# A change to a kernel

A Trainium2 kernel in raw Bass. Each change is traced through the code before it is run; then its result is given, and at the end why.

## The inputs

From the reference program:

~~~python
D_MODEL = 1024
BATCH = 1
SEQ = 512
DEPTH = 2
D_FF = 2816
EPS = 1e-6
ROPE_THETA = 10000.0
Q_BLOCK = 128
N_BRANCH = 3
SB_HEADS = 8
SB_HD = 64
MLA_HEADS = 8
MLA_NOPE = 64
MLA_ROPE = 32
MLA_V = 64
MLA_Q_LORA = 256
MLA_KV_LORA = 128
NSA_HEADS = 8
NSA_GROUPS = 2
NSA_REP = NSA_HEADS // NSA_GROUPS
NSA_HD = 64
CMP_LEN = 32
CMP_STRIDE = 16
CMP_HIDDEN = 128
SLC_LEN = 64
SLC_TOPK = 16
SLC_Q_CHUNK = 64
WIN = 512
FORCE_SCORE = 1e3
NEG_INF = -1e30
SB_W = SB_HEADS * SB_HD
NSA_KV_W = NSA_GROUPS * NSA_HD
IN_SIZES = (SB_W, SB_W, SB_W,
            MLA_Q_LORA, MLA_KV_LORA, MLA_ROPE,
            NSA_HEADS * NSA_HD,
            NSA_KV_W, NSA_KV_W, NSA_KV_W, NSA_KV_W, NSA_KV_W, NSA_KV_W,
            N_BRANCH * NSA_HEADS,
            N_BRANCH * D_MODEL)
N_IN = sum(IN_SIZES)
DEPTH_2 = 1
D_MIX = D_MODEL
GDN_HEADS = 4
GDN_DK = 128
GDN_DV = 128
MLSTM_HEADS = 4
MLSTM_DK = 128
MLSTM_DV = 128
N_DIR = 2
CONV_K = 5
CHUNK = 64
PEER_HEADS = 8
PEER_NKEYS = 128
def setup_inputs(seed=0):
    out = dict(first_inputs(seed))
    for name, value in second_inputs(seed + 1).items():
        if name != "x":
            out[name + "_2"] = value
    return out
def setup_inputs(seed=0):
    import zlib
    import numpy as np
    out = dict(_drawn_inputs(seed))
    spreads = {}
    factors = {'mla_q_norm': 4.257,
     'mla_kv_norm': 3.027,
     'mla_qk_gain_q': 4.301,
     'mla_qk_gain_k': 4.314,
     'nsa_q_gain': 4.6,
     'nsa_k_gain': 4.614,
     'gdn_norm_g_2': 17.104,
     'mlstm_i_bias_2': 31.639,
     'mlstm_norm_g_2': 21.248,
     'norm2_g_2': 9.908,
     'normf_g_2': 7.479}
    for name, (base, spread) in spreads.items():
        noise = np.random.default_rng([zlib.crc32(name.encode()), seed]).standard_normal(out[name].shape)
        drawn = base * np.exp(spread * noise) if base else spread * noise
        out[name] = __import__('jax').numpy.asarray(drawn.astype(out[name].dtype))
    for name, factor in factors.items():
        out[name] = (out[name] * factor).astype(out[name].dtype)
    return out
~~~

## The kernel

This version passes the check below. Parts that the changes do not touch are left out, as marked.

~~~python
from contextlib import ExitStack
import concourse.bass as bass
import numpy as np
from concourse import mybir
F32 = mybir.dt.float32
BF16 = mybir.dt.bfloat16
F32R = mybir.dt.float32r
U32 = mybir.dt.uint32
ALU = mybir.AluOpType
ACT = mybir.ActivationFunctionType
AX = mybir.AxisListType
P = 128
SEQ = 512
TB = SEQ // P
# ... lines 15 to 628 left out
                qk_out(n)
                if n - 1 + QK_SLOTS < QK_STEPS:
                    split_qk(n - 1 + QK_SLOTS)
                if n == 1:
                    split_tok(1)
            for step in range(TOK_STEPS):
                tok_copy(step)
                if step + SLOTS < TOK_STEPS:
                    split_tok(step + SLOTS)
                if step == 1:
                    latents()
                elif step == 2:
                    query_scales()
                    dve.wait_ge(tables_ready, 1)
                    queries(0)
                    queries(1)
                elif step == 3:
                    window_scales()
                    queries(2)
                elif step == 4:
                    queries(3)
        @block.gpsimd
        def _(pool):
            link = chained(pool, pool_chain)
            halves = lambda x: x.rearrange("p t (two c) -> p t two c", two=2)
            def times_gain(to, table, gain, turned):
                c = gain.shape[1]
                if not turned:
                    return nc.gpsimd.tensor_tensor(to, table, spread(gain, TB), ALU.mult)
                gain = gain.rearrange("p (one two c) -> p one two c", one=1, two=2)[:, :, ::-1, :].broadcast_to([P, TB, 2, c // 2])
                return nc.gpsimd.tensor_tensor(halves(to), halves(table), gain, ALU.mult)
            pool.wait_ge(gains_loaded, 48)
            for i in range(QK_SLOTS):
                pool.wait_ge(qk_done[i], QK_STEPS // QK_SLOTS)
            for i in range(2):
                for n, table in enumerate((m.nsa_cos, m.nsa_sin)):
                    times_gain(nsa_table[:, i, n], table, nsa_gain[:, i * HD:(i + 1) * HD], n == 1)
            of_rope = m.small[:, 32 + HD:32 + QK_MLA]
            for n, table in enumerate((m.mla_cos, m.mla_sin)):
                last = times_gain(m.mla_table[:, n], table, of_rope, n == 1)
            last.then_inc(tables_ready, 1)
            columns_in(pool, 0)
            columns_in(pool, 1)
            rope, half_turn, other = m.k_rope, turn_k[:, 0, :, 0:ROPE], turn_k[:, 1, :, 0:ROPE]
            link(nc.gpsimd.tensor_tensor(rope, kr, spread(m.small[:, 32 + QK_MLA + HD:32 + 2 * QK_MLA], TB), ALU.mult))
            link(nc.gpsimd.tensor_tensor(half_turn, rope, m.mla_cos, ALU.mult))
            link(nc.gpsimd.tensor_tensor(halves(other), halves(rope)[:, :, ::-1, :], halves(m.mla_sin), ALU.mult))
            link(nc.gpsimd.tensor_tensor(rope, half_turn, other, ALU.add))
            for i, name in enumerate(("sk", "wk")):
                pool.wait_ge(scales_ready, i + 1)
                x = tok(m, name).rearrange("p t (g c) -> p t g c", g=GROUPS)
                at_ = HEADS + i * GROUPS
                scale = sums[:, :, at_:at_ + GROUPS].rearrange("p t (g one) -> p t g one", one=1).broadcast_to([P, TB, GROUPS, HD])
                link(nc.gpsimd.tensor_tensor(x, x, scale, ALU.mult))
                for g in range(GROUPS):
                    k = x[:, :, g, :]
                    link(nc.gpsimd.tensor_tensor(turn_k[:, 0], k, nsa_table[:, 1, 0], ALU.mult))
                    link(nc.gpsimd.tensor_tensor(halves(turn_k[:, 1]), halves(k)[:, :, ::-1, :], halves(nsa_table[:, 1, 1]), ALU.mult))
                    link(nc.gpsimd.tensor_tensor(k, turn_k[:, 0], turn_k[:, 1], ALU.add))
def swapped(ap, heads, width):
    return ap.rearrange("p h (two c) -> p h two c", two=2)[:, :, ::-1, :]
def spread(ap, heads):
    return ap.rearrange("p (one c) -> p one c", one=1).broadcast_to([ap.shape[0], heads, ap.shape[1]])
def per_head(ap, width):
    return ap.rearrange("p (h one) -> p h one", one=1).broadcast_to([ap.shape[0], ap.shape[1], width])
def mla_prepare(core, m):
    nc = core.nc
    NQ, NKV = HEADS * QK_MLA, HEADS * 2 * HD
    w_uq = m.w_uq.rearrange("p (k c) -> p k c", k=2)
    latent_t = m.late[:, 0:1536].rearrange("p (k t) -> p k t", k=3)
    q_tok, k_tok = ([m.w[:, 8192 + (2 * i + j) * NQ:8192 + (2 * i + j + 1) * NQ] for i in range(2)] for j in range(2))
    by_head = lambda x: x.rearrange("p (h c) -> p h c", h=HEADS)
    key_scales = [m.small[:, 240 + 8 * i:248 + 8 * i] for i in range(2)]
    squares = [m.z[:, 2048 + i * 1280:2048 + (i + 1) * 1280] for i in range(2)]
    turn = m.z[:, 4608:4608 + 2 * HEADS * ROPE].rearrange("p (n h c) -> p n h c", n=2, h=HEADS)
    head_sums = m.small[:, 8:24]
    gains = m.small[:, 24:27]
    head_gain = m.small[0:QK_MLA, 27:29]
    turned, latent_copied, up_done, up_copied, squared, root_in, rooted = (
        core.sem(f"mla_{n}") for n in ("latent_turned", "latent_copied", "up_done", "up_copied", "squared", "root_in", "rooted"))
# ... lines 709 to 714 stand in the diff
        def _(sp):
            core.zero_past(sp)
        @block.tensor
        def _(pe):
            for c in range(3):
                for t in range(TB):
                    last = nc.tensor.transpose(m.bank[:, 4 + c, t * P:(t + 1) * P], m.latent[:, t, c * P:(c + 1) * P], m.ident[:])
                last.then_inc(turned, 1)
            def up(t):
                if t >= 1:
                    pe.wait_ge(up_copied, t)
                tokens = slice(t * P, (t + 1) * P)
                if t == 0:
                    pe.wait_ge(latent_copied, 2)
                for i in range(2):
                    for k in range(2):
                        nc.tensor.matmul(m.bank[:, i, 0:384], latent_t[:, k, tokens], w_uq[:, k, i * 384:(i + 1) * 384],
                                         start=k == 0, stop=k == 1)
                if t == 0:
                    pe.wait_ge(latent_copied, 3)
                for i in range(2):
                    last = nc.tensor.matmul(m.bank[:, 2 + i, :], latent_t[:, 2, tokens], m.w_ukv[:, i * 512:(i + 1) * 512],
                                            start=True, stop=True)
                last.then_inc(up_done, 1)
            up(0)
            for t in range(TB):
                if t + 1 < TB:
# ... lines 742 to 747 stand in the diff
                    for j in range(4):
                        h = (i % 2) * 4 + j
                        last = nc.tensor.transpose(m.bank[0:QK_MLA, 4 + i, j * P:(j + 1) * P],
                                                   src[:, h * QK_MLA:(h + 1) * QK_MLA], m.ident[:])
                    last.then_inc(heads_turned, 1)
        @block.scalar
        def _(act):
            for c in range(3):
                act.wait_ge(turned, c + 1)
                nc.scalar.activation(latent_t[:, c, :], m.bank[:, 4 + c, :], ACT.Copy, scale=gains[:, c:c + 1]).then_inc(latent_copied, 1)
            def copy_heads(t):
                for i, to in enumerate((m.mla_q, m.mla_q, m.mla_k, m.mla_k)):
                    act.wait_ge(heads_turned, 4 * t + i + 1)
                    h0 = (i % 2) * 4
                    nc.scalar.activation(to[:, h0:h0 + 4, t * P:(t + 1) * P], m.bank[0:QK_MLA, 4 + i, :].rearrange("p (h t) -> p h t", h=4),
                                         ACT.Copy, scale=head_gain[:, i // 2:i // 2 + 1]).then_inc(heads_copied, 1)
            for t in range(TB):
                act.wait_ge(up_done, t + 1)
                if t >= 2:
                    act.wait_ge(heads_turned, 4 * (t - 1))
                q, k = by_head(q_tok[t % 2]), by_head(k_tok[t % 2])
                nc.scalar.copy(q.rearrange("p (b h) c -> p b h c", b=2), m.bank[:, 0:2, 0:384].rearrange("p b (h c) -> p b h c", h=4))
                nc.scalar.copy(k[:, :, 0:HD], kv_of(0))
                nc.scalar.copy(m.mla_v[:, t, :].rearrange("p (h c) -> p h c", h=HEADS), kv_of(1)).then_inc(up_copied, 1)
                act.wait_ge(up_copied, t + 1)
                nc.scalar.activation(squares[t % 2][:, 0:NQ], q_tok[t % 2], ACT.Square)
                nc.scalar.activation(by_head(squares[t % 2][:, NQ:]), k[:, :, 0:HD], ACT.Square).then_inc(squared, 1)
                act.wait_ge(root_in, t + 1)
                nc.scalar.activation(head_sums, head_sums, ACT.Sqrt).then_inc(rooted, 1)
                if t >= 1:
                    copy_heads(t - 1)
            copy_heads(TB - 1)
        @block.vector
        def _(dve):
            link = chained(dve, dve_chain)
            for t in range(TB):
                q = by_head(q_tok[t % 2])
                dve.wait_ge(squared, t + 1)
                nc.vector.tensor_reduce(head_sums[:, 0:8], by_head(squares[t % 2][:, 0:NQ]), AX.X, ALU.add)
                link(nc.vector.tensor_reduce(head_sums[:, 8:16], by_head(squares[t % 2][:, NQ:]), AX.X, ALU.add))
                link(nc.vector.tensor_scalar(head_sums[:, 8:16], head_sums[:, 8:16], m.kr_sums[:, t:t + 1], None, ALU.add))
                nc.vector.tensor_scalar(head_sums, head_sums, 1.0 / QK_MLA, EPS, ALU.mult, ALU.add).then_inc(root_in, 1)
                dve.wait_ge(rooted, t + 1)
                link(nc.vector.reciprocal(head_sums, head_sums))
                if t >= 2:
                    dve.wait_ge(k_ready, t - 1)
                nc.vector.tensor_copy(key_scales[t % 2], head_sums[:, 8:16]).then_inc(key_scale, 1)
                link(nc.vector.tensor_scalar(head_sums[:, 0:8], head_sums[:, 0:8], QK_MLA ** -0.5, None, ALU.mult))
                link(nc.vector.tensor_tensor(q, q, per_head(head_sums[:, 0:8], QK_MLA), ALU.mult))
                x = q[:, :, HD:QK_MLA]
                link(nc.vector.tensor_tensor(turn[:, 0], x, spread(m.mla_table[:, 0, t, :], HEADS), ALU.mult))
                link(nc.vector.tensor_tensor(turn[:, 1].rearrange("p h (two c) -> p h two c", two=2), swapped(x, HEADS, ROPE),
                                             spread(m.mla_table[:, 1, t, :], HEADS).rearrange("p h (two c) -> p h two c", two=2), ALU.mult))
                nc.vector.tensor_tensor(x, turn[:, 0], turn[:, 1], ALU.add).then_inc(q_ready, 1)
                dve.wait_ge(q_ready, t + 1)
        @block.gpsimd
        def _(pool):
            for t in range(TB):
                k = by_head(k_tok[t % 2])
                pool.wait_ge(key_scale, t + 1)
                nc.gpsimd.tensor_tensor(k[:, :, 0:HD], k[:, :, 0:HD], per_head(key_scales[t % 2], HD), ALU.mult)
                nc.gpsimd.tensor_tensor(k[:, :, HD:QK_MLA], spread(m.k_rope[:, t, :], HEADS), per_head(key_scales[t % 2], ROPE), ALU.mult)\
                    .then_inc(k_ready, 1)
def attention(core, m, name, q_of, branches, mask, out, stick=False, extra=None, fetched=None, input_gain=None):
    nc = core.nc
    PAIRED = HEADS // 2
    units = [(b, j, n) for b in range(TB) for j in range(PAIRED) for n in range(len(branches))]
    UNITS = len(units)
    RING, WIDE = 3, 2
    TURN = 3 if stick else 2
    PRODUCT = TURN + 1
    SBANK, TBANK, OBANK = 0, 4, 6
    probs, turned_p = m.probs, m.turned_p
    score_done, max_done, exp_done, ready = (core.sem(f"{name}_{n}") for n in ("score_done", "max_done", "exp_done", "ready"))
    p_turned, p_copied_act, p_copied_dve = (core.sem(f"{name}_{n}") for n in ("p_turned", "p_copied_act", "p_copied_dve"))
    pv_done, o_copied, chain, x_hi_ready, first_loaded = (
        core.sem(f"{name}_{n}") for n in ("pv_done", "o_copied", "chain", "x_hi_ready", "first_loaded"))
    x_hi, x_lo = merge_input(m)
    def keys_at(n):
        return (units[n][0] + 1) * P
# ... lines 828 to 831 left out
    with nc.Block() as block:
# ... lines 833 to 840 left out
        def _(pe):
# ... lines 842 to 852 left out
            def turn(n):
# ... lines 854 to 858 left out
                for e in range(2):
                    for kb in range(b + 1):
                        last = nc.tensor.transpose(m.bank[:, TBANK + e, kb * P:(kb + 1) * P], probs[:, n % RING, e, kb * P:(kb + 1) * P],
                                                   m.ident[:])
# ... lines 863 to 961 left out
            if stick:
                link(nc.vector.memset(m.ones_row[:], 1.0))
                link(nc.vector.memset(m.left.rearrange("p n e k -> p (n e k)"), 1.0))
            for n in range(UNITS + TURN):
                if not stick and n < UNITS:
                    top(n)
                if 0 <= n - 1 < UNITS:
                    (left_over if stick else scale)(n - 1)
                if 0 <= n - TURN < UNITS:
                    copy_turned(n - TURN)
                if input_gain is not None and n < UNITS and n % TB == 2:
                    k = n // TB
                    dve.wait_ge(x_hi_ready, k + 1)
                    nc.vector.scalar_tensor_tensor(x_lo[:, k, :], m.x[:, k, :], input_gain[:, k:k + 1], x_hi[:, k, :], ALU.mult, ALU.subtract)
        if stick:
            @block.gpsimd
            def _(pool):
                for n in range(UNITS):
                    keys = keys_at(n)
                    slot = n % RING
                    for e in range(2):
                        pool.wait_ge(max_done, 2 * n + e + 1)
                        if n >= RING:
                            pool.wait_ge(p_turned, 2 * (n - RING) + e + 1)
                        nc.gpsimd.tensor_tensor(probs[:, slot, e, 0:keys], m.odds[:, slot, e, 0:keys], m.left[:, slot, e, 1:keys + 1],
                                                ALU.mult).then_inc(ready, 1)
def constants():
    def angles(width, positions):
        half = width // 2
        inv = np.exp(np.float32(-np.log(10000.0)) * np.arange(half, dtype=np.float32) * np.float32(2.0 / width))
        ang = positions.astype(np.float32)[:, None] * inv.astype(np.float32)[None, :]
        c, s = np.cos(ang), np.sin(ang)
        return np.concatenate([c, c], 1), np.concatenate([-s, s], 1)
    def by_block(table):
        return table.reshape(TB, P, -1).transpose(1, 0, 2).reshape(P, -1)
    def rows(table):
        out = np.zeros((P, table.shape[1]), np.float32)
        out[:len(table)] = table
        return out
    pos = np.arange(SEQ)
    ends = np.arange(N_CMP) * CMP_STRIDE + CMP_LEN - 1
    i = np.arange(P)
    (mla_cos, mla_sin), (nsa_cos, nsa_sin), (end_cos, end_sin) = angles(ROPE, pos), angles(HD, pos), angles(HD, ends)
    seen = ends[None, :] <= pos[:, None]
    return {
        "ident": np.eye(P),
        "causal": np.where(i[None, :] <= i[:, None], 0.0, NEG),
        "strict": np.where(i[None, :] < i[:, None], 0.0, NEG),
        "mla_cos": by_block(mla_cos), "mla_sin": by_block(mla_sin),
        "nsa_cos": by_block(nsa_cos), "nsa_sin": by_block(nsa_sin),
        "end_cos": rows(end_cos), "end_sin": rows(end_sin),
        "cmp_fill": by_block(np.where(seen, 0.0, NEG)), "cmp_seen": by_block(seen.astype(np.float32)),
    }
def const_array():
    return np.concatenate([np.asarray(v, np.float32) for v in constants().values()], axis=1)
def const_places():
    places, n = {}, 0
    for name, table in constants().items():
        places[name] = (n, n + table.shape[1])
        n += table.shape[1]
    return places, n
def nsa_prepare(core, m):
    nc = core.nc
    PAIR = CMP_LEN // 2
    HID = PAIR * CMP_HIDDEN
    HH = HEADS // 2
    WIDE = TB * HH * N_CMP
    w1 = m.w[:, 8192:8192 + 2 * HID].rearrange("p (kv l h) -> p kv l h", kv=2, l=PAIR)
    scores = m.z[:, 0:2 * WIDE].rearrange("p (e x) -> p e x", e=2)
    groups = m.z[:, 0:2 * WIDE].rearrange("p (g n) -> p g n", n=N_CMP)
    windows = m.z[:, 2816:2816 + 2 * GROUPS * N_CMP * PAIR].rearrange("p (kv l g n) -> p kv l g n", kv=2, g=GROUPS, l=PAIR)
    hidden = m.z[:, 4800:4800 + 4 * N_CMP].rearrange("p (g n) -> p g n", g=4)
    kc_tok = m.z[0:N_CMP, 4928:4928 + 128].rearrange("p (h c) -> p h c", h=GROUPS)
    kc_turn = m.z[0:N_CMP, 5056:5056 + 256].rearrange("p (n h c) -> p n h c", n=2, h=GROUPS)
    kc_twice = m.z[0:N_CMP, 5312:5312 + 256]
    turned_p = m.cmp_turned
    top = m.small[:, 0:2 * TB * HH]
    total = m.small[:, 32:32 + 2 * TB * HH]
    kc_sums = m.small[0:N_CMP, 100:100 + GROUPS]
    gains = m.nsa_small[:, 0:2 * HD]
# ... lines 1042 to 1047 stand in the diff
    q_turned, q_copied, k_turned, k_copied, vc_copied, kc_copied = (
        core.sem(f"nsa_{n}") for n in ("q_turned", "q_copied", "k_turned", "k_copied", "vc_copied", "kc_copied"))
    kc_ready, kc_turned, kc_squared, kc_rooted, gates_ready = (
        core.sem(f"nsa_{n}") for n in ("kc_ready", "kc_turned", "kc_squared", "kc_rooted", "gates_ready"))
    score_done, less_max, exp_done, weighed, scaled, turned, p_copied_act, p_copied_dve, chain = (
        core.sem(f"cmp_{n}") for n in ("score_done", "less_max", "exp_done", "weighed", "scaled", "turned", "p_copied_act",
                                       "p_copied_dve", "chain"))
    def copy_place(i):
        return turned_p[:, i * HH:(i + 1) * HH, :], m.bank[0:N_CMP, P_BANKS[i % len(P_BANKS)], :].rearrange("p (h t) -> p h t", h=HH)
    with nc.Block() as block:
        @block.sync
        def _(sp):
            core.zero_past(sp)
        @block.tensor
        def _(pe):
            def turn_queries(t):
                for c in range(4):
                    last = nc.tensor.transpose(m.bank[:, Q_BANK[t], c * P:(c + 1) * P], tok(m, "nq")[:, t, c * P:(c + 1) * P], m.ident[:])
                last.then_inc(q_turned, 1)
            def turn_keys(t):
                for i, name in enumerate(("sk", "wk")):
                    src = tok(m, name)[:, t, :]
                    straight, crossed = (m.bank[:, K_BANK[t], (2 * i + j) * P:(2 * i + j + 1) * P] for j in range(2))
                    nc.tensor.transpose(straight, src, m.ident[:])
                    for g in range(GROUPS):
                        last = nc.tensor.matmul(crossed[pair_half(1 - g), :], src[:, g * HD:(g + 1) * HD], m.ident[:], start=True, stop=True)
                last.then_inc(k_turned, 1)
            for i, name in enumerate(("ck", "cv")):
                for g in range(GROUPS):
                    for t in range(TB):
                        for odd in range(2):
                            last = nc.tensor.matmul(m.bank[pair_half(odd), 4 + 2 * i + g, t * HD:(t + 1) * HD],
                                                    tok(m, name)[:, t, g * HD:(g + 1) * HD], m.ident[:, odd::2], start=True, stop=True)
            last.then_inc(cmp_turned, 1)
            for t in range(3):
                turn_queries(t)
            for kv in range(2):
                pe.wait_ge(windows_ready, 4 * kv + 4)
                to = m.bank[:, HIDDEN, kv * GROUPS * N_CMP:(kv + 1) * GROUPS * N_CMP]
                for l in range(PAIR):
                    last = nc.tensor.matmul(to, w1[:, kv, l, :], windows[:, kv, l].rearrange("p g n -> p (g n)"), start=l == 0,
                                            stop=l == PAIR - 1)
            last.then_inc(hidden_done, 1)
            turn_queries(3)
            for t in range(3):
                turn_keys(t)
            pe.wait_ge(hidden_ready, 1)
            for kv, (to, done) in enumerate((((KC, 128), kc_done), ((VC, 0), vc_done))):
                if kv == 1:
                    pe.wait_ge(q_copied, 3)
                for g in range(GROUPS):
                    last = nc.tensor.matmul(m.bank[0:N_CMP, to[0], to[1] + g * HD:to[1] + (g + 1) * HD], hidden[:, 2 * kv + g, :],
                                            w2[:, kv, :], start=True, stop=True)
                last.then_inc(done, 1)
            turn_keys(3)
            pe.wait_ge(kc_ready, 1)
            for g in range(GROUPS):
                last = nc.tensor.transpose(m.bank[:, KC, 256 + g * N_CMP:256 + (g + 1) * N_CMP], kc_twice[:, g * P:(g + 1) * P],
                                           m.ident[0:N_CMP, 0:N_CMP])
            last.then_inc(kc_turned, 1)
            pe.wait_ge(q_copied, TB)
            pe.wait_ge(k_copied, 1)
            pe.wait_ge(kc_copied, 1)
            for b in range(TB):
                for h in range(HEADS):
                    at_ = (b * HH + h // 2) * N_CMP
# ... lines 1114 to 1119 stand in the diff
            for b in range(TB):
                for e in range(2):
                    i = 2 * b + e
                    if i >= len(P_BANKS):
                        before = i - len(P_BANKS)
                        pe.wait_ge(p_copied_dve if before % 2 else p_copied_act, before // 2 + 1)
                    for j in range(HH):
                        at_ = (b * HH + j) * N_CMP
                        last = nc.tensor.transpose(m.bank[0:N_CMP, P_BANKS[i % len(P_BANKS)], j * P:(j + 1) * P],
                                                   scores[:, e, at_:at_ + N_CMP], m.ident[:])
                    last.then_inc(turned, 1)
        @block.scalar
        def _(act):
            def copy_queries(t):
                act.wait_ge(q_turned, t + 1)
                nc.scalar.copy(m.nsa_q[:, :, t * P:(t + 1) * P], m.bank[:, Q_BANK[t], :].rearrange("p (c t) -> p c t", c=4))\
                    .then_inc(q_copied, 1)
            nc.scalar.activation(tok(m, "gate"), tok(m, "gate"), ACT.Sigmoid).then_inc(gates_ready, 1)
            for t in range(3):
                copy_queries(t)
            act.wait_ge(hidden_done, 1)
            nc.scalar.activation(hidden, m.bank[:, HIDDEN, 0:4 * N_CMP].rearrange("p (g n) -> p g n", g=4), ACT.Gelu_apprx_tanh)\
                .then_inc(hidden_ready, 1)
            copy_queries(3)
            act.wait_ge(vc_done, 1)
            nc.scalar.copy(m.v_cmp, m.bank[0:N_CMP, VC, 0:2 * HD].rearrange("p (g c) -> p g c", g=GROUPS)).then_inc(vc_copied, 1)
            act.wait_ge(kc_squared, 1)
            nc.scalar.activation(kc_sums, kc_sums, ACT.Sqrt).then_inc(kc_rooted, 1)
            act.wait_ge(kc_turned, 1)
            nc.scalar.copy(m.k_cmp, m.bank[:, KC, 256:256 + GROUPS * N_CMP].rearrange("p (g n) -> p g n", g=GROUPS)).then_inc(kc_copied, 1)
            act.wait_ge(less_max, 1)
            nc.scalar.activation(m.z[:, 0:2 * WIDE], m.z[:, 0:2 * WIDE], ACT.Exp).then_inc(exp_done, 1)
            for i in range(0, 2 * TB, 2):
                act.wait_ge(turned, i + 1)
                nc.scalar.copy(*copy_place(i)).then_inc(p_copied_act, 1)
        @block.vector
        def _(dve):
            link = chained(dve, chain)
            def copy_keys(t):
                dve.wait_ge(k_turned, t + 1)
                nc.vector.tensor_copy(m.nsa_k[:, :, t * P:(t + 1) * P], m.bank[:, K_BANK[t], :].rearrange("p (c t) -> p c t", c=4))\
                    .then_inc(k_copied, 1)
            def windows_of(table):
                return table.rearrange("p t (one n) -> p t one n", one=1).broadcast_to([P, TB, HH, N_CMP])
            def by_head(x):
                return x.rearrange("p (t h n) -> p t h n", t=TB, h=HH)
            dve.wait_ge(cmp_turned, 1)
            half = CMP_STRIDE // 2
            for kv in range(2):
                for odd in range(2):
                    rows = slice(odd * HD, (odd + 1) * HD)
                    turned_kv = m.bank[rows, 4 + 2 * kv:6 + 2 * kv, 0:SEQ // 2]
                    for part in range(2):
                        src = turned_kv[:, :, part * half:part * half + N_CMP * half].rearrange("p g (n l) -> p l g n", l=half)
                        pos = place[rows, kv, odd::2][:, part * half:(part + 1) * half]
                        pos = pos.rearrange("p (l g n) -> p l g n", g=1, n=1).broadcast_to([HD, half, GROUPS, N_CMP])
                        nc.vector.tensor_tensor(windows[rows, kv, part * half:(part + 1) * half], src, pos, ALU.add)\
                            .then_inc(windows_ready, 1)
            for t in range(3):
                copy_keys(t)
            dve.wait_ge(kc_done, 1)
            link(nc.vector.tensor_copy(kc_tok, m.bank[0:N_CMP, KC, 128:128 + 2 * HD].rearrange("p (g c) -> p g c", g=GROUPS)))
            link(nc.vector.tensor_tensor(kc_turn[:, 0], kc_tok, kc_tok, ALU.mult))
            link(nc.vector.tensor_reduce(kc_sums, kc_turn[:, 0], AX.X, ALU.add))
            nc.vector.tensor_scalar(kc_sums, kc_sums, 1.0 / HD, EPS, ALU.mult, ALU.add).then_inc(kc_squared, 1)
            dve.wait_ge(kc_rooted, 1)
            link(nc.vector.reciprocal(kc_sums, kc_sums))
            link(nc.vector.tensor_tensor(kc_tok, kc_tok, per_head(kc_sums, HD), ALU.mult))
            link(nc.vector.tensor_tensor(kc_tok, kc_tok, spread(gains[0:N_CMP, HD:2 * HD], GROUPS), ALU.mult))
            link(nc.vector.tensor_tensor(kc_turn[:, 0], kc_tok, spread(m.end_cos[0:N_CMP, :], GROUPS), ALU.mult))
            link(nc.vector.tensor_tensor(kc_turn[:, 1].rearrange("p h (two c) -> p h two c", two=2), swapped(kc_tok, GROUPS, HD),
                                         spread(m.end_sin[0:N_CMP, :], GROUPS).rearrange("p h (two c) -> p h two c", two=2), ALU.mult))
            twice = kc_twice.rearrange("p (h two c) -> p h two c", two=2, c=HD)
            for i in range(2):
                last = nc.vector.tensor_tensor(twice[:, :, i, :], kc_turn[:, 0], kc_turn[:, 1], ALU.add)
            last.then_inc(kc_ready, 1)
            copy_keys(3)
            dve.wait_ge(score_done, 1)
            for e in range(2):
                link(nc.vector.tensor_tensor(by_head(scores[:, e]), by_head(m.bank[:, SCORE + e, 0:WIDE]), windows_of(m.cmp_fill),
# ... lines 1200 to 1498 left out
def allocate(core, m):
# ... lines 1500 to 1526 left out
    m.ident, m.causal, m.strict = c["ident"], c["causal"], c["strict"]
# ... lines 1528 to 1535 left out
    m.bank = core.ctx.enter_context(nc.psum_tensor("bank", [P, 8, SEQ], F32))
def load_start(core, m, a, leaving):
# ... lines 1538 to 1541 left out
    with nc.Block() as block:
# ... lines 1543 to 1558 left out
        def _(dve):
# ... lines 1560 to 1566 left out
            nc.vector.tensor_copy(m.ident_bf[:], m.ident)
            nc.vector.tensor_scalar(m.ident_neg[:], m.ident, -1.0, None, ALU.mult)
# ... lines 1569 to 1750 left out
def gate_rows(core, m):
# ... lines 1752 to 1761 left out
    with nc.Block() as block:
# ... lines 1763 to 1766 left out
        def _(pe):
            for bank, kind in enumerate(("a", "i", "f")):
                for t in range(TB):
                    last = nc.tensor.transpose(m.bank[0:GATE_ROWS, bank, t * P:(t + 1) * P],
                                               m.gates[:, t, KINDS[kind] * GATE_ROWS:(KINDS[kind] + 1) * GATE_ROWS], m.ident)
                last.then_inc(turned, 1)
            pe.wait_ge(ready, 3)
            for kind, src in enumerate((G, shift, xf)):
                for t in range(TB):
                    last = nc.tensor.transpose(m.bank[:, 3 + kind, t * GATE_ROWS:(t + 1) * GATE_ROWS],
                                               src[:, t * P:(t + 1) * P], m.ident[0:GATE_ROWS, 0:GATE_ROWS])
# ... lines 1778 to 1789 left out
        def _(dve):
# ... lines 1791 to 1823 left out
            for d in range(DIRS):
                rows = m.ident[0:GATE_ROWS, d * BACK:d * BACK + GH]
# ... lines 1826 to 1948 left out
def gated_norm(core, m, name, at_chunk, func, gain, coming=None):
# ... lines 1950 to 1959 left out
    with nc.Block() as block:
# ... lines 1961 to 2007 left out
        def _(pe):
            pe.wait_ge(scaled, TB)
            for h in range(GH):
                for t in range(TB):
                    last = nc.tensor.transpose(m.bank[:, h, t * P:(t + 1) * P], m.o_tok[:, t, h * P:(h + 1) * P], m.ident)
# ... lines 2013 to 2027 left out
def conv_and_turn(core, m):
# ... lines 2029 to 2048 left out
    with nc.Block() as block:
# ... lines 2050 to 2119 left out
        def _(pe):
            def turn(to, at_chunk, t, done):
                for h in range(GH):
                    last = nc.tensor.transpose(m.bank[:, to + t, h * P:(h + 1) * P], m.cv[:, at_chunk + h, t * P:(t + 1) * P], m.ident)
                last.then_inc(done, 1)
            def spread_rate(n):
                for t in range(TB):
                    last = nc.tensor.matmul(m.bank[:, HIGH + n % GH, t * P:(t + 1) * P],
                                            rate[:, n * TB + t:n * TB + t + 1].broadcast_to([P, P]), m.ident, start=True, stop=True)
# ... lines 2129 to 2151 left out
            for h in range(GH):
                pe.wait_ge(v_read, h + 1)
                for t in range(TB):
                    last = nc.tensor.transpose(m.bank[:, LOW + h, t * P:(t + 1) * P], m.o_tok[:, t, h * P:(h + 1) * P], m.ident)
# ... lines 2156 to 2165 left out
def delta_inverse(core, m):
# ... lines 2167 to 2189 left out
    with nc.Block() as block:
# ... lines 2191 to 2213 left out
        def _(pe):
# ... lines 2215 to 2227 left out
            def turn(n, d, b, src, needs):
# ... lines 2229 to 2233 left out
                for h in range(GH):
                    last = nc.tensor.transpose(m.bank[:, bank(n, d), h * P:(h + 1) * P], heads(src)[:, h, :], m.ident)
# ... lines 2236 to 2291 left out
        def _(dve):
# ... lines 2293 to 2295 left out
            ident = spread(m.ident, GH)
            for b in range(ROUNDS):
# ... lines 2298 to 2311 left out
                for d in range(LANES):
                    wait_made(dve, "turned_D", d, b)
                    w = buf[d]
                    link[d](nc.vector.tensor_tensor(heads(result(b, d)), heads(m.bank[:, bank("turned_D", d), :]), ident, ALU.add))
# ... lines 2316 to 2564 left out
        def step(instruction, carried=False):
# ... lines 2566 to 2759 left out
def experts(core, m, a, out):
# ... lines 2761 to 2796 left out
    with nc.Block() as block:
# ... lines 2798 to 2815 left out
        def _(pe):
            def turn_h(t):
                for k in range(DK):
                    last = nc.tensor.transpose(wide(H_BANK[t % 2])[:, k * P:(k + 1) * P], m.h[:, k, t * P:(t + 1) * P], m.ident)
                last.then_inc(turned, 1)
            def begin_sum(t):
                if t >= 2:
                    pe.wait_ge(result_ready, t - 1)
                for k in range(DK):
                    nc.tensor.matmul(wide(PE_BANK[t % 2])[:, k * P:(k + 1) * P], m.x[:, k, t * P:(t + 1) * P], m.ident,
# ... lines 2826 to 2851 left out
        def _(act):
            def diagonals(step, i):
                for n in multiplied(step):
                    act.wait_ge(used_v[n], use(step, i))
                    nc.scalar.activation(diagonal[:, n, :], m.ident, ACT.Copy, scale=place(step, i, n)).then_inc(diagonal_ready[n], 1)
# ... lines 2857 to 3130 left out
        core, m = Core(nc, ctx), Memory()
# ... lines 3132 to 3146 left out
~~~

## The check

Each version is built for the chip and then run in the instruction-level simulator with its race detector on. The run must end, and the outputs must be finite and agree with the reference within bounds. A version can fail by a data race, a semaphore race, a deadlock, NaN or inf, wrong values, a read of memory that it has not written, or a refusal by the build. The simulator fills memory that was never written with NaN and refuses most reads of bytes that still belong to an earlier tile. The race detector takes semaphore waits and drains, with what follows from them, as order. Queue order serves between TensorE's matmuls and transposes, except in the row-tile case below; on another engine it does not order a compute instruction's write after an earlier compute instruction's read, whatever the distance. It also counts as data races, when nothing orders them, two engines on one PSUM bank and 32-partition quadrant, reads included; two matmuls from different row tiles of one tiling mode into one bank and quadrant; and two Pool instructions in which different Q7 cores both read or both write the same 16 partitions, the cores being counted from each operand's start partition. A wait on an engine's compute instruction covers its earlier compute instructions. Most reads of SBUF or PSUM bytes last written under another tensor's name are refused, padding included.

## Change 1, to the kernel above

~~~diff
--- before.py
+++ after.py
@@ -709,6 +709,7 @@
     key_scale, q_ready, k_ready, heads_turned, heads_copied = (
         core.sem(f"mla_{n}") for n in ("key_scale", "q_ready", "k_ready", "heads_turned", "heads_copied"))
     dve_chain, pool_chain = core.sem("mla_dve_chain"), core.sem("mla_pool_chain")
+    WARM = (14, 14, 20)
     kv_of = lambda i: m.bank[:, 2:4, :].rearrange("p b (h two c) -> p (b h) two c", two=2, c=HD)[:, :, i, :]
     with nc.Block() as block:
         @block.sync
@@ -742,6 +743,11 @@
                     up(t + 1)
                 q, k = (q_tok[t % 2], q_ready), (k_tok[t % 2], k_ready)
                 for i, (src, ready) in enumerate((q, q, k, k)):
+                    if i == 2 and t >= 1:
+                        if t + 1 == TB:
+                            pe.wait_ge(up_copied, TB)
+                        for _ in range(WARM[t - 1]):
+                            nc.tensor.transpose(m.bank[:, 0, 384:512], m.ident[:], m.ident[:])
                     pe.wait_ge(ready, t + 1)
                     if t >= 1:
                         pe.wait_ge(heads_copied, 4 * (t - 1) + i + 1)
@@ -1042,6 +1048,7 @@
     place = m.nsa_small[:, 2 * HD:2 * HD + 2 * CMP_LEN].rearrange("p (kv l) -> p kv l", kv=2)
     w2 = m.nsa_small[:, 192:192 + 2 * HD].rearrange("p (kv c) -> p kv c", kv=2)
     HIDDEN, KC, VC, SCORE = 3, 3, 2, 4
+    WARM = 48
     Q_BANK, K_BANK, P_BANKS = (0, 1, 2, 4), (5, 6, 7, 0), (6, 7, 0, 1, 2)
     cmp_turned, windows_ready, hidden_done, hidden_ready, kc_done, vc_done = (
         core.sem(f"nsa_cmp_{n}") for n in ("turned", "windows_ready", "hidden_done", "hidden_ready", "kc_done", "vc_done"))
@@ -1114,6 +1121,8 @@
                     last = nc.tensor.matmul(m.bank[:, SCORE + h % 2, at_:at_ + N_CMP], m.nsa_q[pair_half(h), h // 2, b * P:(b + 1) * P],
                                             m.k_cmp[pair_half(h), h // HH, :], start=True, stop=True)
             last.then_inc(score_done, 1)
+            for _ in range(WARM):
+                nc.tensor.transpose(m.bank[:, KC, 0:P], m.ident[:], m.ident[:])
             pe.wait_ge(scaled, 1)
             pe.wait_ge(k_copied, TB)
             pe.wait_ge(vc_copied, 1)
~~~

### Trace

1. The hunks, in order.
 - `mla_prepare`, names: adds `WARM = (14, 14, 20)`, a Python tuple indexed by `t - 1`.
 - `mla_prepare`, TensorE: at `i == 2` and `t >= 1`, adds 14, 14 or 20 transposes of `m.ident` into `m.bank[:, 0, 384:512]`. Only at t = 3 is `pe.wait_ge(up_copied, TB)` placed before them.
 - `nsa_prepare`, names: adds `WARM = 48`.
 - `nsa_prepare`, TensorE: after `score_done`, adds 48 transposes into `m.bank[:, KC, 0:P]`, bank 3 columns 0:128, with no semaphore.

2. Legality of the new operands. `m.ident` is already used as both data and identity in other transposes, and is written under that name before this block. The output is fp32, 128 columns: columns 384:512 lie inside a 512-column bank. `WARM[t - 1]` with t = 1, 2, 3 indexes 0, 1, 2. This is legal.

3. Who else uses bank 0 in `mla_prepare`? TensorE writes it in `up(t)`: `m.bank[:, i, 0:384]` for i = 0, 1. ScalarE reads it: `nc.scalar.copy(q..., m.bank[:, 0:2, 0:384]...)`. Head transposes use banks 4 to 7. Columns 384:512 are read by nobody, so their values do not matter. By the Trainium skill's PSUM page, however, a collision goes by bank and 32-partition quadrant, so disjoint columns do not keep accesses apart.

4. Does the new write disturb accumulation? Each `up` finishes both of its k matmuls with `start=k == 0` and `stop=k == 1` before the warm transposes are issued, and the next group starts with `start` again. Nothing is open in bank 0, and PSUM writes of TensorE land in issue order.

5. TensorE by hand. Before the loop, `up(0)`. At t = 0: `up(1)` after `up_copied >= 1`, then four head groups, no warm transposes. At t = 1: `up(2)` waits `up_copied >= 2`, writes bank 0, and its last matmul raises `up_done` to 3. Then i = 0 waits `q_ready >= 2` and `heads_copied >= 1`; i = 1 waits `heads_copied >= 2`. Then 14 transposes write bank 0, before the waits of i = 2 on `k_ready` and `heads_copied >= 3`.

6. ScalarE for the tokens just produced, its iteration 2: `act.wait_ge(up_done, 3)` and `act.wait_ge(heads_turned, 4)`, then the copy out of banks 0 and 1. `heads_turned` = 4 is reached by TensorE's iteration 0. Both increments precede the warm transposes, so this read does not wait for them.

7. Do the warm transposes wait for that read? The strongest `up_copied` wait before them is 2, from `up(2)`, which covers ScalarE's iterations 0 and 1. The copy at iteration 2 precedes the increment to 3. `heads_copied >= 2` is met inside `copy_heads(0)`, which ScalarE runs at the end of iteration 1, before iteration 2. `q_ready >= 2` comes from VectorE's iteration 1, which needs `rooted >= 2`, again iteration 1. No path orders the read of iteration 2 before the transposes.

8. Could the overlap be remote in time? After `rooted` = 2, ScalarE has four head copies to do before the read, while VectorE does its reciprocal, scaling and rotation before `q_ready` = 2. The two sides proceed independently, and an order that comes only from durations is not one the detector takes.

9. Middle trip t = 2: `up(3)` waits `up_copied >= 3` and raises `up_done` to 4; ScalarE's iteration 3 needs `heads_turned >= 8`, given by TensorE's iteration 1. The 14 transposes again have no wait on `up_copied >= 4`. Same open pair. Last trip t = 3: no further `up`, and `up_copied >= 4` closes every bank 0 read. That wait cannot hang, since ScalarE's iteration 3 needs only `up_done` = 4 and `heads_turned` = 8, both already issued.

10. Bank 3 in `nsa_prepare`. Its readers are the Gelu activation, VectorE's `kc_tok` copy and ScalarE's `k_cmp` copy. TensorE has passed `kc_ready >= 1`, which follows the `kc_tok` copy, and `kc_copied >= 1`, which follows both ScalarE reads in its queue. `P_BANKS` is (6, 7, 0, 1, 2) and the scores use 4 and 5, so nothing printed in this block reads bank 3 later. The 48 transposes close on the `kc_copied` wait. Lines 1200 onward are left out, and nothing here rests on them.

11. Weighing: no deadlock, no semaphore change, no value damage by itself. The fault met first is at t = 1 in `mla_prepare`: TensorE writes bank 0 in all quadrants while ScalarE's read of bank 0 for token block 2 is unordered, repeated at t = 2. The forecast is a PSUM bank conflict reported as a data race.

Verdict before the run: it fails with a data race (chance of passing: 5 in 100).

### Result

The version failed with a data race.

~~~text
PsumBankConflict: PSUM bank conflict (core 0): Activation READ(bank) and the earlier PE WRITE(bank) both use PSUM bank 0, partitions 0-31, and nothing orders them: the earlier instruction is PE instruction #2430 and engine Activation is only synchronized with PE instructions through #2410.
Prior Instruction I-2575 :  PE Matmult out=[dt.float32@bank_set+384:[[4096, 128], [1, 128]]] in=[dt.float32@const_sb_set:[[1528, 128], [1, 128]], dt.float32@const_sb_set:[[1528, 128], [1, 128]]] start_tensor_calc=True stop_tensor_calc=True is_transpose=True tile_size=(128, 128) tile_position=(0, 0) 
Current Instruction I-2716 : ACT TensorCopy wait:S[mla_heads_turned]>=4 out=[dt.float32@weights_set+8192:[[12288, 128], [1, 768]]] in=[dt.float32@bank_set:[[4096, 128], [512, 2], [1, 384]]] 
~~~

## Trying a fix

Steps 5 to 9 found it. The Activation read is the `q_tok[0]` copy at t = 2 (`heads_turned` >= 4); PE instruction #2430, a `WARM` transpose into bank 0 from column 384, lies past #2410. The repair supplies `up_copied >= t + 2`, capped at `TB`.

~~~diff
--- before.py
+++ after.py
@@ -745,6 +745,5 @@
                 for i, (src, ready) in enumerate((q, q, k, k)):
                     if i == 2 and t >= 1:
-                        if t + 1 == TB:
-                            pe.wait_ge(up_copied, TB)
+                        pe.wait_ge(up_copied, min(t + 2, TB))
                         for _ in range(WARM[t - 1]):
                             nc.tensor.transpose(m.bank[:, 0, 384:512], m.ident[:], m.ident[:])
~~~

The waits become 3, 4, 4, so ScalarE's read of bank 0 precedes each group of transposes, and the next read waits for a later `up_done`. The new risk is a deadlock. ScalarE's iterations 2 and 3 need `up_done` 3 and 4 and `heads_turned` 4 and 8, all issued before the waits, and no VectorE wait needs TensorE. Bank 3 in `nsa_prepare` looks closed; only left-out code stays uncertain. Chance of passing: 93 in 100.

The patched version passed the check.

The run confirms that the waits 3, 4 and 4 close the bank 0 conflict and end without deadlock; the patched version was not run on a chip. It cures the fault. It gives up an overlap: at t = 1 and 2 the added transposes, and head groups i = 2 and 3 behind them, now wait for ScalarE's next copy. The forecast's "the next read waits for a later `up_done`" fits t = 1 alone; this block has no later bank 0 read after t = 2 or 3. Its "no VectorE wait needs TensorE" holds only for direct waits: VectorE waits for `squared`, which ScalarE raises only after its wait on `up_done`. ScalarE's copies of iterations 2 and 3 wait directly on VectorE only through `root_in` at 2 and 3, and the `up_done` counts behind those are raised before the new waits.

## Why change 1 failed

The rule comes from the check: two engines on one PSUM bank and quadrant, with nothing ordering them, are a race, reads included and whatever the columns.

Before the change the next bank 0 write after `up(2)` was `up(3)`, behind `up_copied` at 3, which ScalarE raises after its read.

A chip is at risk too: the Trainium skill's PSUM page says a TensorE write overlapping a ScalarE read on one bank and quadrant raises `PSUM_COLLISION` and mostly gives the reader wrong data.

The trace in hindsight. Steps 5 to 7 decided it. Step 2 is not supported by the printed code in "already used as both data and identity in other transposes": every printed transpose outside the diff takes `m.ident` only as the identity. The message shows the new one built and run with both inputs from the constants, so its legality holds anyway. Step 2's claim that `m.ident` is written earlier rests on left-out lines. The pair at t = 2 in step 9 stands by the code but is not named by the message; the patched version orders it as well. Step 10 is wrong that nothing rests on the lines from 1200 on: they continue this block's VectorE code, and a later read of bank 3 there would not be covered by `kc_copied`. Its bank 3 writes stay in the patched version, which passed, and this supports its conclusion.

To carry over. When filler TensorE writes are added to a PSUM bank, find every other engine's read or write of that bank and quadrant, in any columns, and check that waits order each one before or after the filler. For a read of the last refill, a wait that covers only the read before that refill is not enough.
